# A change to a kernel

A Trainium2 kernel in Tile. Each change is traced through the code before it is run; then its result is given, and at the end why.

## The inputs

From the reference program:

~~~python
D_MODEL = 1024
BATCH = 1
SEQ = 512
DEPTH = 1
CHUNK = 64
EPS = 1e-6
D_A = D_MODEL
CONV_A = 3
D_B = D_MODEL
LRU_HEADS = 16
LRU_BW = D_B // LRU_HEADS
CONV_B = 4
LRU_C = 8.0
D_C = D_MODEL
RWKV_HEAD = 64
RWKV_HEADS = D_C // RWKV_HEAD
R_W = 64
R_A = 64
R_V = 32
R_G = 128
LNX_EPS = RWKV_HEAD * 1e-5
D_FF = 4 * D_MODEL
N_BRANCH = 3
COLS_A = 3 * D_A
COLS_B = 2 * D_B
COLS_GATE = N_BRANCH * D_MODEL
COLS_C = 3 * D_C + R_W + R_A + R_G
N_IN = COLS_A + COLS_B + COLS_GATE + COLS_C
DEPTH_2 = 2
GRID_W = 64
Q_BLOCK = 128
ROPE_THETA = 10000.0
MLA_HEADS = 8
MLA_Q_LORA = 512
MLA_KV_LORA = 256
MLA_NOPE = 64
MLA_ROPE = 32
MLA_V = 64
GQA_Q_HEADS = 8
GQA_KV_HEADS = 2
GQA_HEAD_DIM = 64
DIFF_HEADS = 8
DIFF_QK = 64
DIFF_V = 2 * DIFF_QK
REL_BUCKETS = 32
REL_MAX_DIST = 128
MOE_GROUPS = 4
MOE_EXPERTS_PER_GROUP = 8
MOE_EXPERTS = MOE_GROUPS * MOE_EXPERTS_PER_GROUP
MOE_TOP_K = 2
MOE_HIDDEN = 512
MOE_BLOCK = 128
AB_IN = sum(AB_SPLITS)
C_OUT = DIFF_HEADS * DIFF_V
def setup_inputs(seed=0):
    out = dict(first_inputs(seed))
    for name, value in second_inputs(seed + 1).items():
        if name != "x":
            out[name + "_2"] = value
    return out
def setup_inputs(seed=0):
    import zlib
    import numpy as np
    out = dict(_drawn_inputs(seed))
    spreads = {}
    factors = {'merge_b': 8.0,
     'lru_conv_b': 5.93,
     'lru_ba': 8.0,
     'lru_bi': 8.0,
     'rwkv_w2': 8.0,
     'rwkv_a0': 3.889,
     'rwkv_a2': 3.914,
     'rwkv_kk': 3.74,
     'rwkv_ka': 3.554,
     'rwkv_lnx_g': 3.142,
     'rwkv_lnx_b': 8.0,
     'norm_mix_2': 8.0,
     'norm_ffn_2': 4.076,
     'ab_q_a_norm_2': 8.0,
     'ab_w_qb_2': 3.135,
     'ab_kv_a_norm_2': 8.0,
     'ab_mla_qn_2': 8.0,
     'ab_mla_kn_2': 8.0,
     'ab_gqa_qn_2': 8.0,
     'ab_gqa_kn_2': 8.0,
     'c_qn_2': 8.0,
     'c_kn_2': 8.0,
     'c_lam_q1_2': 6.641,
     'c_lam_k1_2': 3.791,
     'c_lam_q2_2': 5.016,
     'c_lam_k2_2': 200.0,
     'c_subln_2': 8.0,
     'moe_b_group_2': 5.707,
     'moe_b_expert_2': 7.805}
    for name, (base, spread) in spreads.items():
        noise = np.random.default_rng([zlib.crc32(name.encode()), seed]).standard_normal(out[name].shape)
        drawn = base * np.exp(spread * noise) if base else spread * noise
        out[name] = __import__('jax').numpy.asarray(drawn.astype(out[name].dtype))
    for name, factor in factors.items():
        out[name] = (out[name] * factor).astype(out[name].dtype)
    return out
~~~

## The kernel

This version passes the check below. Parts that the changes do not touch are left out, as marked.

~~~python
import math
from contextlib import ExitStack
import numpy as np
import concourse.bass as bass
import concourse.tile as tile
from concourse import mybir
F32 = mybir.dt.float32
F32R = mybir.dt.float32r
I32 = mybir.dt.int32
AF = mybir.ActivationFunctionType
ALU = mybir.AluOpType
AX = mybir.AxisListType
PSUM = bass.MemoryType.PSUM
DRAM = bass.MemoryType.DRAM
P = 128
T = 512
D = 1024
NJ = D // P
# ... lines 19 to 78 left out
    return dict(ident=np.eye(P, dtype=np.float32))
# ... lines 80 to 89 left out
def split3(nc, hi, lo, full, eng_lo=None):
    nc.scalar.activation(hi, full, AF.Copy)
    (eng_lo or nc.vector).tensor_tensor(lo, full, hi.bitcast(F32), op=ALU.subtract)
# ... lines 93 to 96 left out
def row_squares(nc, K, ss, x, b, half, eng=None, junk=None):
# ... lines 98 to 102 left out
def inv_rms(nc, K, ss, b, n=D, eps=1e-6):
# ... lines 104 to 107 left out
    nc.gpsimd.tensor_tensor(r, v, K.mhalf, op=ALU.pow)
    return r
def sums(K, name):
    return K.small.tile([P, 4, 2], F32, tag="ss" + name, name="ss" + name)
# ... lines 112 to 126 left out
def plan(K, w, gate=None):
    K.plan += [(w[i], gate) for i in range(w.shape[0])]
def to_channels(nc, K, ps, xn, k):
    pt = ps.tile([P, T], F32, tag="mm", name="pt")
# ... lines 131 to 133 left out
def channels(nc, K, ps, xn, gain, shift=None, tmp=None):
    for k in range(NJ):
        pt = to_channels(nc, K, ps, xn, k)
# ... lines 137 to 151 left out
    K.chunks, K.n_chunks = g, 0
def first_block(tc, K, d, stage=9, dbg=None):
# ... lines 154 to 156 left out
    es2 = ExitStack()
# ... lines 158 to 168 left out
    hh, hl = K.hh, K.hl
# ... lines 170 to 178 left out
    V = lambda n, j: pv[:, VI[n] * NJ + j: VI[n] * NJ + j + 1]
# ... lines 180 to 186 left out
    ident = K.ident
# ... lines 188 to 239 left out
    K.plan, K.got = [(d["win"][i], None) for i in order], []
# ... lines 241 to 262 left out
    def side(g, wait=0):
        sides.append([g, wait])
    def shift(out, src, mu, om):
        nc.scalar.activation(out, src, AF.Copy, scale=om)
# ... lines 267 to 285 left out
    NB = 2
# ... lines 287 to 310 left out
        nc.gpsimd.tensor_tensor(r, r, K.mhalf.unsqueeze(1).to_broadcast([P, 4, 2]), op=ALU.pow)
# ... lines 312 to 319 left out
    def rkv(j, st):
# ... lines 321 to 362 left out
        def rest():
            rn = head_turn(rb)
            kk = ks
# ... lines 366 to 382 left out
            for hb in range(2):
# ... lines 384 to 386 left out
                for c8 in range(8):
# ... lines 388 to 390 left out
                    for h in range(2):
                        q = slice(64 * h, 64 * h + 64)
                        nc.tensor.matmul(pm[q, c8], bk[q, c].rearrange("p a l -> p (a l)"),
                                         ar[q, :, c], start=True, stop=True,
                                         tile_position=(64 * h, 64 * h))
# ... lines 396 to 400 left out
            for hb in range(2):
# ... lines 402 to 404 left out
                for c8 in range(8):
# ... lines 406 to 408 left out
                    for h in range(2):
                        q = slice(64 * h, 64 * h + 64)
                        nc.tensor.matmul(pb[q, c8], bk[q, c].rearrange("p a l -> p (a l)"), ident[q, q], start=True, stop=True,
                                         tile_position=(64 * h, 64 * h))
                nc.scalar.activation(BK[:, hb * 8:hb * 8 + 8], pb, AF.Copy)
            yield
            for hb in range(2):
# ... lines 416 to 418 left out
                for c8 in range(8):
# ... lines 420 to 422 left out
                    for h in range(2):
                        q = slice(64 * h, 64 * h + 64)
                        o = slice(64 * h + 32, 64 * h + 64)
                        nc.tensor.matmul(pb[o, c8], vs[q, c * L:(c + 1) * L], cen[q, q], start=True, stop=True,
                                         tile_position=(64 * h, 64 * h + 32))
# ... lines 428 to 439 left out
            for g in range(4):
                if g == 2:
                    yield
                for c4 in range(4):
                    c = 4 * g + c4
                    for h in range(2):
                        o2 = slice(64 * h + 32, 64 * h + 64)
                        nc.tensor.matmul(pb[h][32 * c4:32 * c4 + 32, g], MT[o2, c, 0:L], st["vz"][o2, c, jj], start=True, stop=True,
                                         tile_position=(64 * h + 32, 32 * c4))
# ... lines 449 to 464 left out
        at = tp.tile([2 * n, L, L], F32, tag="at", name="at", bufs=1)
# ... lines 466 to 507 left out
    def chain(st):
        Vz = st["vz"]
        u0 = None
        ys = [psx.tile([P, T], F32, tag="y", name="y") for _ in range(NB)]
        heads = [(jj, h, slice(64 * h, 64 * h + 64)) for jj in range(NB) for h in range(2)]
        for c in range(NCH):
            uv = Vz[:, c]
            if c:
                for jj, h, q in heads:
                    nc.tensor.matmul(psr[64 * h:64 * h + 32, 0, jj], st["MT"][jj][q, c, 0:L], u0[q, jj], start=True, stop=True,
                                     tile_position=(64 * h, 64 * h))
                uv = tp.tile([P, NB, 64], F32, tag="uv", name="uv")
                nc.vector.tensor_tensor(uv, psr[:, 0], Vz[:, c], op=ALU.add)
            if c < NCH - 1:
                for jj, h, q in heads:
                    nc.tensor.matmul(psr[q, 1, jj], st["BK"][jj][q, c], uv[q, jj], start=True, stop=True,
                                     tile_position=(64 * h, 64 * h))
# ... lines 525 to 536 left out
            u0 = un
        return ys
    gc, m_d = {}, set()
    def rwkv_out(j, st, y):
# ... lines 541 to 555 left out
        while j not in m_d:
            yield
        m_ = reload_m(j)
        while j not in gc:
            yield
        nc.vector.scalar_tensor_tensor(ysb, gc.pop(j), 1.0, ysb, op0=ALU.add, op1=ALU.mult)
        nc.gpsimd.tensor_tensor(m_, m_, ysb, op=ALU.add)
# ... lines 563 to 566 left out
    def reload_m(j):
        m_ = wtile("m")
# ... lines 569 to 588 left out
        for _ in range(3):
# ... lines 590 to 599 left out
    def abg(j):
# ... lines 601 to 634 left out
        m_ = wtile("m")
        nc.vector.scalar_tensor_tensor(m_, t, 1.0, ya, op0=ALU.add, op1=ALU.mult)
# ... lines 637 to 642 left out
        nc.gpsimd.tensor_tensor(m_, m_, hb, op=ALU.add)
# ... lines 644 to 651 left out
    def batch(b):
# ... lines 653 to 657 left out
        ys = chain(st)
# ... lines 659 to 675 left out
    for j, (tag, shape, bufs) in enumerate([("AM", [P, 4, P], 2)] * 2 + [("MV", [P, 2, 4, 64], 2)] * 2 + [("wc", [P, NCH, L + 1], 1), ("wi", [P, NCH, L + 1], 1)]):
# ... lines 677 to 688 left out
    K.grow = xp.tile([P, D], F32, name="grow")
    K.es_gm = ExitStack()
# ... lines 691 to 710 left out
        for _ in range(1 + n_tick[0] % 2):
# ... lines 712 to 754 left out
    def up(g):
        gh = gp.tile([P, G, T], F32R, tag="gh", name="gh")
        gl = gp.tile([P, G, T], F32R, tag="gl", name="gl")
        for q in range(G):
            wh, wl = weights(nc, K)
            tick()
            o = ps.tile([P, T], F32, tag="mm", name="o1")
            for k in range(NJ):
                need(K, k)
                c = slice(k * P, (k + 1) * P)
                mm3(nc, o, wh[:, c], wl[:, c], hh[:, k], hl[:, k], k == 0, k == NJ - 1)
            r = tp.tile([P, T], F32, tag="r", name="r")
            nc.scalar.activation(r, o, AF.Relu)
            nc.gpsimd.tensor_tensor(r, r, r, op=ALU.mult)
            split3(nc, gh[:, q], gl[:, q], r)
        return gh, gl
# ... lines 771 to 786 left out
    K.v1 = K.small.tile([P, 4], F32, tag="fv", name="v1", bufs=1)
# ... lines 788 to 798 left out
        for _ in mod_channels(nc, K, ps, xn, 0, 0, xnp):
# ... lines 800 to 818 left out
def lay_out_second(i):
# ... lines 820 to 828 left out
    mq, mk, gq, gk = (g(f"ab_{n}")[0] for n in ("mla_qn", "mla_kn", "gqa_qn", "gqa_kn"))
# ... lines 830 to 846 left out
def ada(tc, K, d, tp, ps):
# ... lines 848 to 850 left out
    th = K.small.tile([P, NJ], F32, tag="cth", name="cth")
# ... lines 852 to 856 left out
    K.norms = K.cg.tile([P, 4 * NJ], F32, name="norms")
    nc.sync.dma_start(K.norms, d["norms"])
    K.mod = []
    K.dgate = K.dram.tile([2, 2, D], F32, name="dgate")
    for l in range(2):
        mod = K.cg.tile([P, 6, NJ], F32, name=f"mod{l}")
        for q in range(6):
# ... lines 864 to 872 left out
            for h in range(2):
# ... lines 874 to 876 left out
                for k in range(4):
                    nc.tensor.transpose(o[:, k], acc[:, h * T + k * P:h * T + (k + 1) * P], K.ident)
# ... lines 879 to 882 left out
        K.mod.append(mod)
def mod_gain(nc, K, l, s):
    t = K.small.tile([P, NJ], F32, tag="mg", name="mg")
# ... lines 886 to 891 left out
    K.es_wp = ExitStack()
    K.wp = K.es_wp.enter_context(tc.tile_pool(name=f"wp{l}", bufs=2, side="right", reuse_waits="tile"))
# ... lines 894 to 919 left out
def tok_product(nc, K, psa, n, kper, nk, lhs, done=None):
    acc = [psa.tile([P, T], F32, tag="acc", name="acc")[:, :n] for _ in range(4)]
    for i in range(nk // kper):
        wh, wl = weights(nc, K)
        for b in range(4):
            t = slice(b * P, (b + 1) * P)
            for q in range(kper):
                k = i * kper + q
                ah, al = lhs(k)
                c = slice(q * n, (q + 1) * n)
# ... lines 930 to 937 left out
    nc.gpsimd.tensor_tensor(out, out, K.mhalf.to_broadcast(list(out.shape)), op=ALU.pow)
def residual(nc, K, psa, x, lhs, ss, side):
    n_ = [0]
    for half in range(2):
        c = slice(half * T, (half + 1) * T)
# ... lines 943 to 949 left out
def scores(nc, S, qT, kT, rows, t):
    kw = dict(tile_position=(rows.start, 0)) if rows.stop - rows.start <= 64 else {}
# ... lines 952 to 954 left out
def pipeline(n, stages):
    last = max(lag for lag, _ in stages)
# ... lines 957 to 960 left out
def attention_ab(tc, K, d, dbg=None):
# ... lines 962 to 974 left out
    hlhs = lambda k: (K.hh[:, k], K.hl[:, k])
# ... lines 976 to 980 left out
    for b, a in enumerate(tok_product(nc, K, psa, 512, 2, NJ, hlhs)):
        nc.scalar.activation(gq[:, b, 0:8].rearrange("p h e -> p (h e)"), a, AF.Copy)
    for b, a in enumerate(tok_product(nc, K, psa, 256, 4, NJ, hlhs)):
        nc.scalar.activation(gq[:, b, 8:12].rearrange("p (h q) e -> p h q e", q=2),
                             a[:, :128].rearrange("p (h e) -> p h e", e=64).unsqueeze(2).to_broadcast([P, 2, 2, 64]), AF.Copy)
        nc.scalar.activation(vg[:, b].rearrange("p h e -> p (h e)"), a[:, 128:], AF.Copy)
    def head_stats(t, nh, e, b, tag):
        sq = tp.tile([P, 16 * 96], F32, tag="sq", name="sq", bufs=1)[:, :nh * e]
        nc.scalar.activation(sq, t[:, b].rearrange("p h e -> p (h e)"), AF.Square)
        ss = K.small.tile([P, 16], F32, tag="nm", name="ss" + tag, bufs=4)[:, :nh]
        nc.vector.tensor_reduce(ss, sq.rearrange("p (h e) -> p h e", e=e), axis=AX.X, op=ALU.add)
        rr = K.small.tile([P, nh], F32, tag="rr" + tag, name="rr" + tag, bufs=4)
# ... lines 993 to 1017 left out
    for b, a in enumerate(tok_product(nc, K, psa, 512, 2, NJ, hlhs)):
        nc.scalar.activation(cq[:, b], a, AF.Copy)
        nc.scalar.activation(K.junk, cq[:, b], AF.Square, accum_out=st[:, 0, b:b + 1])
    for b, a in enumerate(tok_product(nc, K, psa, 288, 2, NJ, hlhs)):
        nc.scalar.activation(ckv[:, b], a, AF.Copy)
# ... lines 1023 to 1028 left out
    for k in range(6):
        src = cq[:, :, k * P:(k + 1) * P] if k < 4 else ckv[:, :, (k - 4) * P:(k - 3) * P]
        pt = ps.tile([P, T], F32, tag="mm", name="pt")
        for b in range(4):
            nc.tensor.transpose(pt[:, b * P:(b + 1) * P], src[:, b], K.ident)
        nc.scalar.activation(cth[:, k], pt, AF.Copy, scale=lng[:, k:k + 1])
        nc.vector.scalar_tensor_tensor(ctl[:, k], pt, lng[:, k:k + 1], cth[:, k].bitcast(F32), op0=ALU.mult, op1=ALU.subtract)
    r1 = K.small.tile([P, 16], F32, tag="nm", name="r1", bufs=4)[:, :4]
    nc.gpsimd.tensor_tensor(r1, K.v1, K.mhalf.to_broadcast([P, 4]), op=ALU.pow)
# ... lines 1038 to 1040 left out
    def heads_T(src, n, tag, scale, ps):
        pt = ps.tile([P, T], F32, tag="mm", name="ht")
        for b in range(4):
            nc.tensor.transpose(pt[:n, b * P:(b + 1) * P], src[:, b], K.ident)
        h = qt.tile([P, T], F32R, tag=tag + "h", name=tag + "h")
        lo = qt.tile([P, T], F32R, tag=tag + "l", name=tag + "l")
        nc.scalar.activation(h[:n], pt[:n], AF.Copy, scale=scale)
# ... lines 1048 to 1065 left out
    for i in range(2):
        for b, a in enumerate(tok_product(nc, K, psa, 384, 2, 4, clhs)):
            nc.scalar.activation(mq[:, b, 4 * i:4 * i + 4].rearrange("p h e -> p (h e)"), a, AF.Copy, scale=sr[:, 0, b:b + 1])
    for i in range(2):
        if i:
            prepare(0, ps)
        for b, a in enumerate(tok_product(nc, K, psa, 512, 2, 2, vlhs)):
            a4 = a.rearrange("p (h e) -> p h e", e=128)
            nc.scalar.activation(mq[:, b, 8 + 4 * i:12 + 4 * i, 0:64], a4[:, :, :64], AF.Copy, scale=sr[:, 1, b:b + 1])
            nc.scalar.activation(va[:, b, 4 * i:4 * i + 4], a4[:, :, 64:], AF.Copy, scale=sr[:, 1, b:b + 1])
# ... lines 1076 to 1084 left out
    def ahead(n):
# ... lines 1086 to 1097 left out
    def soft(n):
        u, b = n // 4, n % 4
        S = pss.tile([P, T], F32, tag="S", name="S")
        scores(nc, S, qTs[u], kTs[u], slice(64 * (u % 2), 64 * (u % 2) + 64) if u < 8 else slice(0, 96), slice(b * P, (b + 1) * P))
        nm = K.small.tile([P, 16], F32, tag="nm", name="nm", bufs=4)[:, 0:1]
        nc.vector.tensor_reduce(nm, S, axis=AX.X, op=ALU.max, negate=True)
        pr = prs[n] = pp.tile([P, T], F32, tag="pr", name="pr", bufs=4)
        s = K.small.tile([P, 1], F32, tag="s", name="s", bufs=4)
# ... lines 1106 to 1108 left out
    def turn(n):
# ... lines 1110 to 1112 left out
        pt = pst.tile([P, 4, P], F32, tag="mm", name="prT")
        for k in range(4):
            nc.tensor.transpose(pt[:, k], prs[n][:, k * P:(k + 1) * P], K.ident)
        if b % 2:
            nc.scalar.activation(PTs[u][:, :, b * P:(b + 1) * P], pt, AF.Copy)
        else:
            nc.vector.tensor_copy(PTs[u][:, :, b * P:(b + 1) * P], pt)
    def values(n):
# ... lines 1121 to 1124 left out
        for k in range(4):
            for i in range(2):
                v = vg[:, k, j // 2] if j < 4 else va[:, k, 2 * (j - 4) + i]
                nc.tensor.matmul(o[64 * i:64 * i + 64], v, PTs[2 * j + i][:, k], start=k == 0, stop=k == 3, tile_position=(0, 64 * i))
        j = (j + 4) % 8
        nc.scalar.activation(K.hh[:, j], o, AF.Copy)
        nc.vector.tensor_tensor(K.hl[:, j], o, K.hh[:, j].bitcast(F32), op=ALU.subtract)
    pipeline(64, [(0, ahead), (0, soft), (0, side), (3, turn), (4, values)])
    esB.close()
    es.close()
    K.es_gm.close()
    finish_mixer(tc, K, l, hlhs)
def plan_out(K, wo):
    for h in range(2):
        plan(K, wo[:, h], K.grow[:, h * T:(h + 1) * T])
def finish_mixer(tc, K, l, lhs):
    nc = tc.nc
    open_moe(tc, K, l)
    with tc.tile_pool(name=f"psao{l}", bufs=4, space=PSUM, reuse_waits="tile") as psa, \
            tc.tile_pool(name=f"pslo{l}", bufs=1, space=PSUM, reuse_waits="tile") as psl:
        K.ss = sums(K, "x")
        residual(nc, K, psa, K.x, lhs, K.ss, router(nc, K, l, psl))
    K.es_wp.close()
# ... lines 1148 to 1154 stand in the diff
    reset = np.tile((np.arange(4 * NE) % 4 != 0).astype(np.float32)[None], (P, 1))
    iota = np.tile(np.arange(256, dtype=np.float32)[None], (P, 1))
    sp = (np.arange(P, dtype=np.float32)[:, None] + 128 * np.arange(16, dtype=np.float32)[None])
    im8 = np.tile(np.arange(8, dtype=np.float32)[None] - 8, (P, 1))
    e64 = np.tile(64 * np.arange(NE, dtype=np.float32)[None], (P, 1))
    return dict(mo_t=np.ascontiguousarray(np.concatenate([tri, im8, e64, reset], 1)), mo_c=np.ascontiguousarray(np.concatenate([iota, sp], 1)))
def lay_out_moe(i):
    g = lambda n: np.asarray(i[n + "_2"])
    wr = []
    br = []
    for l in range(2):
        w = np.concatenate([g("moe_w_group")[l], g("moe_w_expert")[l].transpose(1, 0, 2).reshape(D, NE)], 1)
        w = np.concatenate([w, np.zeros((D, 28), w.dtype)], 1)
        wr.append(w.reshape(NJ, P, 64).transpose(1, 0, 2))
        br.append(np.concatenate([g("moe_b_group")[l], g("moe_b_expert")[l].reshape(NE)]))
    return dict(mo_wr=np.ascontiguousarray(np.stack(wr)), mo_br=np.ascontiguousarray(np.stack(br)),
                moe_w_up=g("moe_w_up"), moe_w_down=g("moe_w_down"))
def open_moe(tc, K, l):
    nc, d = tc.nc, K.d
    K.es_moe, K.es_ew = ExitStack(), ExitStack()
    K.cm = cm = K.es_moe.enter_context(tc.tile_pool(name=f"cm{l}", bufs=1, reuse_waits="tile"))
    K.ew = K.es_ew.enter_context(tc.tile_pool(name=f"ew{l}", bufs=K.new, reuse_waits="tile"))
# ... lines 1177 to 1180 left out
    K.moe = (load([P, 256 + 16], d["mo_c"], "mc"), load([P, NJ, 64], d["mo_wr"][l], "wr"), load([P, 36], d["mo_br"][l:l + 1].to_broadcast([P, 36]), "br"))
def router(nc, K, l, ps):
    mc, wr, br = K.moe
    V, S_ = nc.vector, nc.scalar
# ... lines 1185 to 1187 left out
    pl = [ps.tile([P, 4, 36], F32, tag="pl", name="pl", bufs=2) for _ in range(3)]
    part = K.cm.tile([P, 4, 36], F32, name="part")
    K.logits = le, lg = K.cm.tile([P, 4, NE], F32, name="le"), K.cm.tile([P, 4, 4], F32, name="lg")
    K.router = gain, shift, wr
    K.rows = K.cm.tile([P, 2, T], F32, name="rows")
# ... lines 1193 to 1198 left out
        V.tensor_tensor(br, br, o, op=ALU.add)
        V.tensor_tensor(wr, wr, gain.unsqueeze(2).to_broadcast([P, NJ, 64]), op=ALU.mult)
    def turn(half, b):
        pt = ps.tile([P, 4, P], F32, tag="x", name="pt", bufs=2)
        for k in range(4):
            nc.tensor.transpose(pt[:, k], x[:, b, half * T + k * P:half * T + k * P + P], K.ident)
        if half or b % 2:
            S_.activation(turned[b], pt, AF.Copy)
        else:
            V.tensor_copy(turned[b], pt)
    def mult(half, b):
        o = pl[half + b // 3 if half else 0][:, b]
        if half:
            nc.tensor.matmul(o, K.ident, part[:, b], start=True, stop=False)
        for k in range(4):
            nc.tensor.matmul(o, turned[b][:, k], wr[:, 4 * half + k, 0:36], start=half == 0 and k == 0, stop=k == 3)
        if half == 0 and b == 3:
            V.tensor_copy(part, pl[0])
# ... lines 1217 to 1219 left out
    def side(n):
# ... lines 1221 to 1228 left out
        if n >= 12:
            K.rr.append(inv_rms(nc, K, K.ss, n - 12))
# ... lines 1231 to 1241 left out
def moe(tc, K, d, l, dbg=None):
# ... lines 1243 to 1251 left out
    px = pool(f"px{l}", 2, space=PSUM, side="left")
    pu = pool(f"pu{l}", 1, space=PSUM, side="left")
    pd = pool(f"pd{l}", 1, space=PSUM, side="left")
    gk = pool(f"gk{l}", 2)
    t1 = pool1(f"mt{l}")
    V, G_, S_ = nc.vector, nc.gpsimd, nc.scalar
# ... lines 1258 to 1264 left out
    hlv = K.hl.rearrange("p k t -> p (k t)").rearrange("p (b f) -> p b f", f=D)
    def modulate(eng, out, src, k):
        if eng is S_:
            S_.activation(out, src, AF.Identity, scale=gain[:, k:k + 1], bias=shift[:, k:k + 1])
# ... lines 1269 to 1271 left out
    for b in range(4):
        for h in range(2):
            c = slice(h * T, (h + 1) * T)
            if b < 2:
                G_.tensor_scalar(hhv[:, b, c], x[:, b, c], rr[b], 0.0, op0=ALU.mult, op1=ALU.add)
            else:
                S_.activation(hhv[:, b, c], x[:, b, c], AF.Copy, scale=rr[b])
            if b < 2:
                V.scalar_tensor_tensor(hlv[:, b, c], x[:, b, c], rr[b], hhv[:, b, c].bitcast(F32), op0=ALU.mult, op1=ALU.subtract)
            else:
                t = t1.tile([P, T], F32, tag="tab", name="lo")
                G_.tensor_scalar(t, x[:, b, c], rr[b], 0.0, op0=ALU.mult, op1=ALU.add)
                G_.tensor_tensor(hlv[:, b, c], t, hhv[:, b, c].bitcast(F32), op=ALU.subtract)
# ... lines 1285 to 1294 left out
        V.tensor_reduce(mx, v, axis=AX.X, op=ALU.max)
        q = tl(m, n)
        V.tensor_tensor(q, v, bc(mx.unsqueeze(2), m, n), op=ALU.is_equal)
        V.tensor_tensor(q, q, bc(im8[:, :n].unsqueeze(1), m, n), op=ALU.mult)
        mn = tl(m)
        V.tensor_reduce(mn, q, axis=AX.X, op=ALU.min)
# ... lines 1301 to 1307 left out
    V.tensor_tensor(ohs, oh1, oh2, op=ALU.add)
# ... lines 1309 to 1314 left out
    pc = px.tile([P, 5, NE], F32, tag="c", name="pc")
# ... lines 1316 to 1319 left out
    for i, oh in enumerate((oh1, oh2)):
        V.tensor_tensor(A[:, i].rearrange("p b (g e) -> p b g e", e=8), v4(oh), og, op=ALU.mult)
    far, sl_ = tl(NE, 4), tl(NE, 4)
    V.tensor_scalar(far, rank, float(CAP), BIG, op0=ALU.is_ge, op1=ALU.mult)
    V.tensor_tensor(sl_, rank, bc(e64.unsqueeze(2), NE, 4), op=ALU.add)
    V.tensor_tensor(far, far, sl_, op=ALU.add)
    prod = tl(2, 4, NE)
    slot, slot2 = tl(2, 4, keep=True), tl(2, 4, keep=True)
    by = lambda t: bc(t.rearrange("p e b -> p b e").unsqueeze(1), 2, 4, NE)
    V.tensor_tensor(prod, A, by(far), op=ALU.mult)
    V.tensor_reduce(slot, prod, axis=AX.X, op=ALU.add)
    def gather(g, xe):
        Gm = gk.tile([P, 4, 256], F32R, tag="Gm", name="Gm", bufs=1)
        sg = slot
        if g:
            sg = K.small.tile([P, 2, 4], F32, tag="sg", name="sg")
            V.tensor_scalar(sg, slot2, -256.0 * g, None, op0=ALU.add)
        for b in range(4):
            V.tensor_scalar(Gm[:, b], iota, sg[:, 0, b:b + 1], None, op0=ALU.is_equal)
        for b in range(4):
            V.scalar_tensor_tensor(Gm[:, b], iota, sg[:, 1, b:b + 1], Gm[:, b].bitcast(F32), op0=ALU.is_equal, op1=ALU.add)
        yield
        for k2 in range(4):
            t = gk.tile([P, 2, 256], F32, tag=f"xe{k2}", name="xe", bufs=1)
            o = px.tile([P, 2, 256], F32, tag="x", name="xg")
            for i in range(2):
                c = slice((2 * k2 + i) * P, (2 * k2 + i + 1) * P)
                for b in range(4):
                    nc.tensor.matmul(o[:, i], hhv[:, b, c], Gm[:, b], start=b == 0, stop=False)
                    nc.tensor.matmul(o[:, i], hlv[:, b, c], Gm[:, b], start=False, stop=b == 3)
            for i in range(2):
                modulate(S_ if i else V, t[:, i], o[:, i], 2 * k2 + i)
            xe.append(t)
            yield
    def load_e(src, e, i):
        t = ew.tile([P, 2, D], F32, tag="ew", name="ew")
        rows = slice(2 * i * P, (2 * i + 2) * P)
        if isinstance(e, int):
            nc.sync.dma_start(t, src[l, e, rows].rearrange("(k p) f -> p k f", p=P))
        else:
            nc.sync.dma_start(t, src[l, bass.ds(e, 1), rows].rearrange("o (k p) f -> p (o k) f", p=P))
        return t
    def pair_experts(q):
        if 2 * q < FIXED:
            return 2 * q, 2 * q + 1
        return [nc.values_load(seat[0:1, e:e + 1], engines=(mybir.EngineType.SP,), min_val=0, max_val=NE - 1) for e in (2 * q, 2 * q + 1)]
    late = []
    def up(q, es2, xe, step=lambda i: None):
        held = []
        c0 = (q % 2) * P
        o = [pu.tile([P, T], F32, tag=f"u{h}", name=f"u{h}") for h in range(2)]
        for i in range(4):
            step(i)
            ws = [load_e(d["moe_w_up"], e, i) for e in es2]
# ... lines 1374 to 1380 stand in the diff
                        s = slice(64 * z, 64 * z + 64)
                        nc.tensor.matmul(o[h][s], xe[i][:, kk, c0 + 64 * z:c0 + 64 * z + 64], ws[z][:, kk, h * T:(h + 1) * T],
                                         start=k == 0, stop=k == NJ - 1, tile_position=(0, 64 * z))
        return o, held
    ge = tl(4, 4)
    V.tensor_tensor(ge, lg, bc(gmx.unsqueeze(2), 4, 4), op=ALU.subtract)
    S_.activation(ge, ge, AF.Exp)
    gs = tl(4)
    V.tensor_reduce(gs, ge, axis=AX.X, op=ALU.add)
    e2 = tl(4, 4)
    V.tensor_tensor(e2, m2.rearrange("p (b g) -> p b g", g=4), m1.rearrange("p (b g) -> p b g", g=4), op=ALU.subtract)
    V.tensor_tensor(e2, e2, ohg, op=ALU.mult)
    d2 = tl(4)
    V.tensor_reduce(d2, e2, axis=AX.X, op=ALU.add)
    S_.activation(d2, d2, AF.Exp)
    gate = tl(2, 4, keep=True)
    V.scalar_tensor_tensor(gs, d2, 1.0, gs, op0=ALU.add, op1=ALU.mult)
    V.reciprocal(gate[:, 0], gs)
    V.tensor_tensor(gate[:, 1], gate[:, 0], d2, op=ALU.mult)
    rows, grow = K.rows, gp.tile([P, 2, T], F32, name="grow")
    def turned(src, q):
        o = px.tile([P, T], F32, tag="c", name="rowt")
        for b in range(4):
            nc.tensor.matmul(o[:, b * P:(b + 1) * P], src[:, q, b:b + 1].to_broadcast([P, P]), K.ident, start=True, stop=True)
        return o
    def turn(n, src, q, dst):
        o = turned(src, q)
        if n % 2:
            S_.activation(dst, o, AF.Copy)
# ... lines 1410 to 1414 left out
    def past():
        pn = px.tile([P, NE], F32, tag="c", name="pn")
# ... lines 1417 to 1421 left out
        V.tensor_reduce(top, mine, axis=AX.X, op=ALU.max)
        V.scalar_tensor_tensor(mine, mine, top, e64, op0=ALU.is_equal, op1=ALU.mult)
        V.tensor_reduce(es, mine, axis=AX.X, op=ALU.max)
        V.tensor_scalar(mine, e64, es, None, op0=ALU.is_equal)
        V.tensor_scalar(top, es, -1.0, float(CAP * MORE), op0=ALU.mult, op1=ALU.add)
        V.tensor_scalar(seats, mine, top, None, op0=ALU.mult)
        V.tensor_tensor(seats[:, MORE:MORE + 1], seats[:, MORE:MORE + 1], top, op=ALU.subtract)
        V.tensor_tensor(prod, A, bc(seats.unsqueeze(1).unsqueeze(1), 2, 4, NE), op=ALU.mult)
        move = tl(2, 4)
        V.tensor_reduce(move, prod, axis=AX.X, op=ALU.add)
        V.tensor_tensor(slot2, slot, move, op=ALU.add)
        V.tensor_tensor(seats, seats, e64, op=ALU.add)
        V.tensor_scalar(seat, seats, 1.0 / CAP, None, op0=ALU.mult)
        nb = tl(NE)
        V.tensor_scalar(nb, cnt, float(CAP), None, op0=ALU.is_gt)
# ... lines 1437 to 1439 left out
        V.tensor_tensor(nbm, nb, mine, op=ALU.mult)
        V.tensor_reduce(own, nbm, axis=AX.X, op=ALU.max)
        V.tensor_scalar(own, own, 1.0, None, op0=ALU.max)
        V.tensor_tensor(nb, nb, nbm, op=ALU.subtract)
        inc = tl(NE)
        V.tensor_tensor_scan(inc, nb, nb, 0.0, op0=ALU.add, op1=ALU.bypass)
        V.tensor_scalar(inc, inc, own, None, op0=ALU.add)
        exc = tl(NE)
        V.tensor_tensor(exc, inc, nb, op=ALU.subtract)
        V.tensor_scalar(mine, mine, -1.0, 1.0, op0=ALU.mult, op1=ALU.add)
        V.tensor_tensor(exc, exc, mine, op=ALU.mult)
# ... lines 1451 to 1454 left out
        V.tensor_reduce(tabr, tab, axis=AX.X, op=ALU.add)
# ... lines 1456 to 1461 left out
        V.tensor_tensor(sl_, rank, bc(exc.unsqueeze(2), NE, 4), op=ALU.add)
        V.tensor_scalar(far, rank, float(CAP), BIG, op0=ALU.is_lt, op1=ALU.mult)
        V.tensor_tensor(sl_, sl_, far, op=ALU.subtract)
        V.tensor_tensor(prod, A, by(sl_), op=ALU.mult)
        V.tensor_reduce(oslot, prod, axis=AX.X, op=ALU.add)
    g2b = K.grow
    gate_rows(nc, K, g2b, l, 1)
    xe = []
    rows0 = gather(0, xe)
# ... lines 1471 to 1474 left out
            past()
            for q in range(2):
                turn(q, slot2, q, rows[:, q])
        if i == 2:
            for q in range(2):
                turn(q + 1, gate, q, grow[:, q])
    hidden = up(0, pair_experts(0), xe, step)
    es1.close()
    sp64 = K.cm.tile([P, 1], F32, name="sp64")
    V.tensor_copy(sp64[0:64], sp[0:64, 0:1])
    V.tensor_scalar(sp64[64:128], sp[64:128, 0:1], -64.0, None, op0=ALU.add)
    keep = dict(sp64=sp64, oslot=oslot, orow=rows, grow=grow, iota=iota, sp=sp, g2b=g2b, tabi=tabi, hhv=hhv, hlv=hlv, modulate=modulate)
    wk = pool(f"wk{l}", 2)
    def slots_of(rows, places, GT, tmp, gs1):
        for i in range(2):
            V.scalar_tensor_tensor(tmp, rows[i], places, grow[:, i], op0=ALU.is_equal, op1=ALU.mult, accum_out=gs1[:, i:i + 1])
# ... lines 1491 to 1507 stand in the diff
            pass
        pt = px.tile([P, 4, P], F32, tag="x", name="aT")
# ... lines 1510 to 1516 stand in the diff
            for kk in range(2):
                k = 2 * i + kk
                for h in range(2):
                    for z in range(2):
# ... lines 1521 to 1533 stand in the diff
                for z in range(2):
                    nc.tensor.matmul(u[a][64 * z:64 * z + 64], xo[:, k], held[k // 2][:, k % 2, a * T + z * 256:a * T + z * 256 + 256],
                                     start=k == 0, stop=k == NJ - 1, tile_position=(0, 64 * z))
# ... lines 1537 to 1572 stand in the diff
                y = wk.tile([P, T], F32, tag="sl", name="y", bufs=1)
# ... lines 1574 to 1590 stand in the diff
    with tc.manual_schedule(engines={mybir.EngineType.PE}):
        for q in range(NE // 2):
            ahead, then = [], xe
            if q % 2 and q < NE // 2 - 1:
# ... lines 1595 to 1610 stand in the diff
    es.close()
    K.es_ew.close()
    overflow(tc, K, d, l, keep | dict(xo=xo))
    es_g.close()
    if l == 0:
        open_wp(tc, K, 1)
    K.es_moe.close()
def gather_more(nc, K, og, iota, hhv, hlv, modulate, xo, new_gm, new_xr, new_ps):
    V, S_ = nc.vector, nc.scalar
    Gm = new_gm()
    for b in range(4):
        V.tensor_scalar(Gm[:, b], iota[:, :64], og[:, 0, b:b + 1], None, op0=ALU.is_equal)
    for b in range(4):
        V.scalar_tensor_tensor(Gm[:, b], iota[:, :64], og[:, 1, b:b + 1], Gm[:, b].bitcast(F32), op0=ALU.is_equal, op1=ALU.add)
    for h in range(2):
        o = new_ps()
        for b in range(4):
            for i, w in enumerate((hhv, hlv)):
                nc.tensor.matmul(o[:64], Gm[:, b], w[:, b, h * T:(h + 1) * T], start=b == 0 and i == 0, stop=b == 3 and i == 1)
        xr = new_xr()[:64]
        S_.activation(xr, o[:64], AF.Copy)
        o = new_ps().rearrange("p (c e) -> p c e", e=P)[:, :, :64]
        for c in range(4):
            nc.tensor.transpose(o[:, c], xr[:, c * P:(c + 1) * P], K.ident[:64, :64])
        for c in range(4):
            modulate(V if h else S_, xo[:, 4 * h + c], o[:, c], 4 * h + c)
def overflow(tc, K, d, l, k_):
    nc = tc.nc
    V, G_, S_ = nc.vector, nc.gpsimd, nc.scalar
    x = K.x
    oslot, orow, grow, iota, sp, g2b, tabi, hhv, hlv = (k_[n] for n in ("oslot", "orow", "grow", "iota", "sp", "g2b", "tabi", "hhv", "hlv"))
    xe = k_["xo"]
# ... lines 1643 to 1650 left out
    def block(it):
        with tc.tile_pool(name=f"ow{l}", bufs=6, reuse_waits="tile") as ow, \
                tc.tile_pool(name=f"ok{l}", bufs=1, reuse_waits="tile") as wk, \
                tc.tile_pool(name=f"op{l}", bufs=2, space=PSUM, reuse_waits="tile") as ps, \
                tc.tile_pool(name=f"oq{l}", bufs=1, space=PSUM, reuse_waits="tile") as pq:
# ... lines 1656 to 1661 left out
            sg = wk.tile([P, 2, 4], F32, name="sg")
            V.tensor_scalar(sg, oslot, sp64[:, 1:2], None, op0=ALU.subtract)
            gather_more(nc, K, sg, iota, hhv, hlv, modulate, xe, lambda: wk.tile([P, 4, 64], F32R, name="Gm"),
                        lambda: wk.tile([P, T], F32, tag="xr", name="xr", bufs=2), lambda: pq.tile([P, T], F32, tag="y", name="xg"))
            for q in range(2):
                o = pq.tile([P, T], F32, tag="y", name="rowt")
                for b in range(4):
                    nc.tensor.matmul(o[:, b * P:(b + 1) * P], oslot[:, q, b:b + 1].to_broadcast([P, P]), K.ident, start=True, stop=True)
                V.tensor_copy(orow[:, q], o)
            spq = wk.tile([P, 1], F32, name="spq")
            V.tensor_tensor(spq, sp64[:, 0:1], sp64[:, 1:2], op=ALU.add)
            gs = wk.tile([P, 2], F32, name="gs")
            GT = wk.tile([P, T], F32R, name="GT")
            tm = wk.tile([P, T], F32, name="tm")
            for i in range(2):
                V.scalar_tensor_tensor(tm, orow[:, i], spq, grow[:, i], op0=ALU.is_equal, op1=ALU.mult, accum_out=gs[:, i:i + 1])
            V.tensor_tensor(gs[:, 0:1], gs[:, 0:1], gs[:, 1:2], op=ALU.add)
            V.tensor_scalar(tm, orow[:, 0], spq, None, op0=ALU.is_equal)
            V.scalar_tensor_tensor(GT, orow[:, 1], spq, tm, op0=ALU.is_equal, op1=ALU.add)
            u = [pq.tile([P, T], F32, tag=f"u{a}", name=f"u{a}")[:, :256] for a in range(2)]
            for i in range(4):
                w = load_e(d["moe_w_up"], i)
                for kk in range(2):
                    k = 2 * i + kk
                    for a in range(2):
                        for z in range(2):
                            nc.tensor.matmul(u[a][64 * z:64 * z + 64], xe[:, k], w[:, kk, a * T + z * 256:a * T + z * 256 + 256],
                                             start=k == 0, stop=k == NJ - 1, tile_position=(0, 64 * z))
            sl = wk.tile([P, 256], F32, name="sl")
            S_.activation(sl, u[0], AF.Silu)
            V.scalar_tensor_tensor(sl, u[1], gs[:, 0:1], sl, op0=ALU.mult, op1=ALU.mult)
            pt = ps.tile([P, 2, P], F32, tag="x", name="aT")
            for c in range(2):
                nc.tensor.transpose(pt[:, c], sl[:, c * P:(c + 1) * P], K.ident)
            aT = wk.tile([P, 2, P], F32, name="aT")
            S_.activation(aT, pt, AF.Copy)
            y = pq.tile([P, T], F32, tag="y", name="y")
            for i in range(2):
                w = load_e(d["moe_w_down"], i)
                for kk in range(2):
                    for z in range(2):
                        nc.tensor.matmul(y[64 * z:64 * z + 64], aT[:, kk, 64 * i:64 * i + 64], w[:, kk, z * T:(z + 1) * T],
                                         start=i == 0 and kk == 0, stop=i == 1 and kk == 1, tile_position=(0, 64 * z))
            ys = wk.tile([P, T], F32, name="ys")
            yh = wk.tile([P, T], F32R, name="yh")
            yl = wk.tile([P, T], F32R, name="yl")
            for h in range(2):
                q = slice(64 * h, 64 * h + 64)
                V.tensor_tensor(ys[q], y[q], g2b[q, h * T:(h + 1) * T], op=ALU.mult)
            split3(nc, yh, yl, ys)
            for b in range(4):
                for h in range(2):
                    q = slice(64 * h, 64 * h + 64)
                    o = ps.tile([P, T], F32, tag="c", name="cb", bufs=3)
                    t = GT[q, b * P:(b + 1) * P]
                    nc.tensor.matmul(o, t, yh[q], start=True, stop=False, tile_position=(64 * h, 0))
                    nc.tensor.matmul(o, t, yl[q], start=False, stop=True, tile_position=(64 * h, 0))
                    c = slice(h * T, (h + 1) * T)
# ... lines 1720 to 1747 left out
def bias_rows(tc, K, d, wtile, ps):
    nc = tc.nc
    drf = K.dram.tile([8, NR], F32, name="drf")
    K.drb = K.dram.tile([8, P, NR], F32, name="drb")
    rb = wtile("rb_")
    nc.sync.dma_start(rb[:32, :8], d["rel_bias"])
    for h in range(2):
        c = slice(h * T, (h + 1) * T)
# ... lines 1756 to 1758 left out
        nc.tensor.matmul(o[:8], rb[:32, :8], oh[:32], start=True, stop=True, tile_position=(0, 0))
# ... lines 1760 to 1762 left out
def c_constants(nc, K, d, tp):
    V, S_ = nc.vector, nc.scalar
# ... lines 1765 to 1775 left out
    S_.activation(ls, ls, AF.Exp)
    nlam = K.cg.tile([P, 1], F32, name="nlam")
    V.scalar_tensor_tensor(nlam, ls[:, 1:2], -LAMBDA_INIT, ls[:, 0:1], op0=ALU.add, op1=ALU.subtract)
    K.cc = gains, sub, nlam
def mixer_c(tc, K, d, dbg=None):
    nc = tc.nc
    V, G_, S_ = nc.vector, nc.gpsimd, nc.scalar
# ... lines 1783 to 1796 left out
    hlhs = lambda k: (K.hh[:, k], K.hl[:, k])
    with tc.tile_pool(name="cxn", bufs=1, reuse_waits="tile") as xp:
# ... lines 1799 to 1804 left out
        for _ in mod_channels(nc, K, ps, xn, l, 0, xp):
            pass
# ... lines 1807 to 1811 left out
    def heads_T(src, tag, g, ps):
        pt = ps.tile([P, T], F32, tag="mm", name="ht")
        for b in range(4):
            nc.tensor.transpose(pt[:, b * P:(b + 1) * P], src[:, b], K.ident)
        h = qt.tile([P, T], F32R, tag=tag + "h", name=tag + "h")
        lo = qt.tile([P, T], F32R, tag=tag + "l", name=tag + "l")
        S_.activation(h, pt, AF.Copy, scale=g)
        V.scalar_tensor_tensor(lo, pt, g, h.bitcast(F32), op0=ALU.mult, op1=ALU.subtract)
        return h, lo
    st = {}
    def prepare(h, ps):
        gi = h // 4
        e = slice(h % 4 * 128, h % 4 * 128 + 128)
# ... lines 1825 to 1832 left out
        c.rs = K.small.tile([P, 4, 2], F32, tag="rs", name="rs", bufs=3)
        c.A = {}
    for gi in range(2):
        for wi, nm in ((0 + gi, "q"), (2 + gi, "k"), (4 + gi, "v")):
# ... lines 1837 to 1839 left out
            for b, a in enumerate(tok_product(nc, K, psa, T, 2, NJ, hlhs)):
                if b % 2 or nm != "v":
                    S_.activation(t[:, b], a, AF.Copy)
# ... lines 1843 to 1847 left out
                S_.activation(sq, t[:, b], AF.Square)
                ss = K.small.tile([P, 8], F32, tag="css", name="css")
                V.tensor_reduce(ss, sq.rearrange("p (h e) -> p h e", e=64), axis=AX.X, op=ALU.add)
                rr = K.small.tile([P, 8], F32, tag="crr", name="crr", bufs=10)
                pow_rows(nc, K, ss, 64, 1e-6, rr)
                later.append((t[:, b].rearrange("p (h e) -> p h e", e=64), rr))
            while len(later) > (0 if nm == "v" else 4):
                tv, rr = later.pop(0)
                G_.tensor_tensor(tv, tv, rr.unsqueeze(2).to_broadcast([P, 8, 64]), op=ALU.mult)
# ... lines 1857 to 1864 left out
    def ahead(n):
        if n % 4 == 2 and n // 4 < 7:
            prepare(n // 4 + 1, pst)
    def soft(n):
        c, b = st[n // 4], n % 4
        t = slice(b * P, (b + 1) * P)
        pr = []
        sm = K.small.tile([P, 2], F32, tag="sm", name="sm", bufs=4)
        for s in range(2):
            S = pss.tile([P, T], F32, tag="S", name="S")
            scores(nc, S, c.qT, c.kT, slice(64 * s, 64 * s + 64), t)
            p = pp.tile([P, T], F32, tag=f"p{s}", name=f"p{s}", bufs=3)
            mx = K.small.tile([P, 1], F32, tag="mx", name="mx", bufs=6)
            V.tensor_tensor_reduce(p, S, c.Tb[:, 384 - P * b:896 - P * b], 1.0, -3.0e38, ALU.add, ALU.max, mx)
            G_.tensor_scalar(mx, mx, -1.0, 0.0, op0=ALU.mult, op1=ALU.add)
            S_.activation(p, p, AF.Exp, bias=mx, accum_out=sm[:, s:s + 1])
            pr.append(p)
        V.reciprocal(c.rs[:, b], sm)
        rho = K.small.tile([P, 1], F32, tag="rho", name="rho", bufs=4)
        V.scalar_tensor_tensor(rho, c.rs[:, b, 1:2], sm[:, 0:1], nlam, op0=ALU.mult, op1=ALU.mult)
        c.A[b] = pp.tile([P, T], F32, tag="A", name="A", bufs=3)
        V.scalar_tensor_tensor(c.A[b], pr[1], rho, pr[0], op0=ALU.mult, op1=ALU.add)
    def turn(n):
# ... lines 1888 to 1891 left out
        for k in range(4):
            nc.tensor.transpose(pt[:, k], c.A[b][:, k * P:(k + 1) * P], K.ident)
        S_.activation(c.PT[:, :, b * P:(b + 1) * P], pt, AF.Copy)
    def values(n):
# ... lines 1896 to 1902 left out
        ss = K.small.tile([P, 4], F32, tag="oss", name="oss")
        sq = tp.tile([P, T], F32, tag="sq", name="osq")
        c.on = tp.tile([P, 4, P], F32, tag="on", name="on")
        S_.activation(c.on, o, AF.Copy)
        for b in range(4):
            S_.activation(sq[:, b * P:(b + 1) * P], c.on[:, b], AF.Square, scale=c.rs[:, b, 0:1], accum_out=ss[:, b:b + 1])
        rr = K.small.tile([P, 4], F32, tag="orr", name="orr")
        pow_rows(nc, K, ss, 128, 1e-6, rr)
        V.tensor_tensor(rr, rr, c.rs[:, :, 0], op=ALU.mult)
        G_.tensor_tensor(c.on, c.on, rr.unsqueeze(2).to_broadcast([P, 4, P]), op=ALU.mult)
    def finish(n):
# ... lines 1914 to 1917 left out
        for b in range(4):
            nc.tensor.transpose(pt[:, b * P:(b + 1) * P], st[h].on[:, b], K.ident)
# ... lines 1920 to 1932 left out
def program(tc, d, out):
    nc = tc.nc
    with ExitStack() as es:
# ... lines 1936 to 1942 left out
        K.ident = cg.tile([P, P], F32, name="ident")
# ... lines 1944 to 1949 left out
        K.hl = hp.tile([P, NJ, T], F32R, name="hl")
# ... lines 1951 to 1972 left out
~~~

## The check

Each version is built for the chip and then run in the instruction-level simulator with its race detector on. The run must end, and the outputs must be finite and agree with the reference within bounds. A version can fail by a data race, a semaphore race, a deadlock, NaN or inf, wrong values, a read of memory that it has not written, or a refusal by the build. The simulator fills memory that was never written with NaN and refuses most reads of bytes that still belong to an earlier tile. Tile gives a tile its slot at its first write; tiles of one tag take their slots in the order in which the code first writes them, while other ready work may be reordered; a deadlock over slots is found when the kernel is built.

## Change 1, to the kernel above

~~~diff
--- before.py
+++ after.py
@@ -1148,7 +1148,7 @@
 NE = 32
 CAP = 64
 FIXED = 4
-MORE = 31
+MORE = 29
 BIG = 1.0e6
 def moe_constants():
     tri = (np.arange(P)[:, None] < np.arange(P)[None, :]).astype(np.float32) - 1
@@ -1374,7 +1374,7 @@
             held.append(ws[1])
             for kk in range(2):
                 k = 2 * i + kk
-                if 1 < k < 7 and late:
+                for _ in range(min(len(late), 2 if len(late) > 8 else 1) if 1 < k < 7 else 0):
                     late.pop(0)()
                 for h in range(2):
                     for z in range(2):
@@ -1491,17 +1491,18 @@
         V.tensor_tensor(gs1[:, 0:1], gs1[:, 0:1], gs1[:, 1:2], op=ALU.add)
         V.tensor_scalar(tmp, rows[0], places, None, op0=ALU.is_equal)
         V.scalar_tensor_tensor(GT, rows[1], places, tmp, op0=ALU.is_equal, op1=ALU.add)
-    def pair(q, xe, between, more=None):
+    def pair(q, xe, between):
+        here = q == MORE // 2
         es2 = pair_experts(q)
         gs1 = K.small.tile([P, 2], F32, tag="gs1", name="gs1")
         GT = wk.tile([P, T], F32R, tag="GT", name="GT")
         aT = wk.tile([P, 4, P], F32, tag="aT", name="aT", bufs=1)
         tmp = wk.tile([P, T], F32, tag="sl", name="tmp", bufs=1)
         slots_of((rows[:, 0], rows[:, 1]), sp[:, q:q + 1], GT, tmp, gs1)
-        o, held = up(q, es2, xe) if q else hidden
+        u, held = up(q, es2, xe) if q else hidden
         sl = wk.tile([P, T], F32, tag="sl", name="sl", bufs=1)
-        S_.activation(sl, o[0], AF.Silu)
-        V.scalar_tensor_tensor(sl, o[1], gs1[:, 0:1], sl, op0=ALU.mult, op1=ALU.mult)
+        S_.activation(sl, u[0], AF.Silu)
+        V.scalar_tensor_tensor(sl, u[1], gs1[:, 0:1], sl, op0=ALU.mult, op1=ALU.mult)
         while late:
             late.pop(0)()
         for _ in between:
@@ -1510,7 +1511,7 @@
         for k in range(4):
             nc.tensor.transpose(pt[:, k], sl[:, k * P:(k + 1) * P], K.ident)
         S_.activation(aT, pt, AF.Copy)
-        down = more(held) if more else None
+        extra = more_up(held, m_[1]) if here else None
         o = [pd.tile([P, T], F32, tag=f"d{h}", name=f"d{h}") for h in range(2)]
         for i in range(2):
             ws = [load_e(d["moe_w_down"], e, i) for e in es2]
@@ -1521,13 +1522,16 @@
                         s = slice(64 * z, 64 * z + 64)
                         nc.tensor.matmul(o[h][s], aT[:, k, s], ws[z][:, kk, h * T:(h + 1) * T],
                                          start=k == 0, stop=k == 3, tile_position=(0, 64 * z))
-            if down:
-                down(i, ws[1])
-        return GT, o
-    def more(held):
-        gs = K.small.tile([P, 2], F32, tag="gs1", name="gso")
-        GT = m_["GT"] = gk.tile([P, T], F32R, tag="xe0", name="GTo", bufs=1)
+            held.append(ws[1])
+        if here:
+            combine_more(m_[0], more_down(extra, held[4:]))
+        combine(GT, o)
+    def more_slots():
+        gs = K.small.tile([P, 2], F32, tag="gso", name="gso", bufs=1)
+        GT = gk.tile([P, T], F32R, tag="Gm", name="GTo", bufs=1)
         slots_of([turned(oslot, q) for q in range(2)], sp64, GT, wk.tile([P, T], F32, tag="sl", name="tmo", bufs=1), gs)
+        return GT, gs
+    def more_up(held, gs):
         u = [pu.tile([P, T], F32, tag=f"u{a}", name=f"uo{a}")[:, :256] for a in range(2)]
         for k in range(NJ):
             for a in range(2):
@@ -1537,36 +1541,39 @@
         sl = wk.tile([P, T], F32, tag="sl", name="slo", bufs=1)[:, :256]
         S_.activation(sl, u[0], AF.Silu)
         V.scalar_tensor_tensor(sl, u[1], gs[:, 0:1], sl, op0=ALU.mult, op1=ALU.mult)
-        aT = gk.tile([P, 2, P], F32, tag="xe1", name="aTo", bufs=1)
-        ws = []
-        def down(i, w):
-            ws.append(w)
-            if i == 0:
-                pt = px.tile([P, 4, P], F32, tag="x", name="aTo")[:, :2]
-                for c in range(2):
-                    nc.tensor.transpose(pt[:, c], sl[:, c * P:(c + 1) * P], K.ident)
-                S_.activation(aT, pt, AF.Copy)
-                m_["y"] = pu.tile([P, T], F32, tag="u0", name="yo")
-                return
-            y = m_["y"]
-            for i, w in enumerate(ws):
-                for kk in range(2):
-                    for z in range(2):
-                        nc.tensor.matmul(y[64 * z:64 * z + 64], aT[:, kk, 64 * i:64 * i + 64], w[:, kk, z * T:(z + 1) * T],
-                                         start=i == 0 and kk == 0, stop=i == 1 and kk == 1, tile_position=(0, 64 * z))
-        return down
-    m_ = {}
-    def more_out():
-        y = gk.tile([P, T], F32, tag="xe1", name="ys", bufs=1)
-        yh = gk.tile([P, T], F32R, tag="xe2", name="yho", bufs=1)
-        yl = gk.tile([P, T], F32R, tag="xe3", name="ylo", bufs=1)
+        return sl
+    def more_down(sl, ws):
+        pt = px.tile([P, 4, P], F32, tag="x", name="aTo")[:, :2]
+        for c in range(2):
+            nc.tensor.transpose(pt[:, c], sl[:, c * P:(c + 1) * P], K.ident)
+        aT = wk.tile([P, 2, P], F32, tag="aTo", name="aTo", bufs=1)
+        S_.activation(aT, pt, AF.Copy)
+        y = pu.tile([P, T], F32, tag="u0", name="yo")
+        for i, w in enumerate(ws):
+            for kk in range(2):
+                for z in range(2):
+                    nc.tensor.matmul(y[64 * z:64 * z + 64], aT[:, kk, 64 * i:64 * i + 64], w[:, kk, z * T:(z + 1) * T],
+                                     start=i == 0 and kk == 0, stop=i == 1 and kk == 1, tile_position=(0, 64 * z))
+        return y
+    def combine_more(GT, o):
+        y = wk.tile([P, T], F32, tag="sl", name="yo", bufs=1)
+        yhl = [wk.tile([P, T], F32R, tag="y" + n, name="yo" + n, bufs=1) for n in "hl"]
         for h in range(2):
             q = slice(64 * h, 64 * h + 64)
-            V.tensor_tensor(y[q], m_["y"][q], g2b[q, h * T:(h + 1) * T], op=ALU.mult)
-        split3(nc, yh, yl, y)
-        return yh, yl
-    def combine(GT, o, also=None):
-        yhl, extra = [], []
+            V.tensor_tensor(y[q], o[q], g2b[q, h * T:(h + 1) * T], op=ALU.mult)
+        split3(nc, *yhl, y, eng_lo=G_)
+        def part(b):
+            ob = [px.tile([P, T], F32, tag="c", name="cb") for _ in range(2)]
+            for i in range(2):
+                for h in range(2):
+                    q = slice(64 * h, 64 * h + 64)
+                    nc.tensor.matmul(ob[h], GT[q, b * P:(b + 1) * P], yhl[i][q], start=i == 0, stop=i == 1, tile_position=(64 * h, 0))
+            for h in range(2):
+                c = slice(h * T, (h + 1) * T)
+                V.tensor_tensor(x[:, b, c], x[:, b, c], ob[h], op=ALU.add)
+        late.extend(lambda b=b: part(b) for b in range(4))
+    def combine(GT, o):
+        yhl = []
         def part(h, b):
             c = slice(h * T, (h + 1) * T)
             if b == 0:
@@ -1574,17 +1581,10 @@
                 yhl[:] = (wk.tile([P, T], F32R, tag="y" + n, name="y" + n, bufs=1) for n in "hl")
                 V.tensor_tensor(y, o[h], g2b[:, c], op=ALU.mult)
                 split3(nc, *yhl, y, eng_lo=G_)
-                if also and h == 0:
-                    extra[:] = also()
             t = GT[:, b * P:(b + 1) * P]
             ob = px.tile([P, T], F32, tag="c", name="cb")
             nc.tensor.matmul(ob, t, yhl[0], start=True, stop=False)
-            nc.tensor.matmul(ob, t, yhl[1], start=False, stop=not extra)
-            if extra:
-                q = slice(64 * h, 64 * h + 64)
-                t = m_["GT"][q, b * P:(b + 1) * P]
-                for i in range(2):
-                    nc.tensor.matmul(ob, t, extra[i][q], start=False, stop=i == 1, tile_position=(64 * h, 0))
+            nc.tensor.matmul(ob, t, yhl[1], start=False, stop=True)
             V.tensor_tensor(x[:, b, c], x[:, b, c], ob, op=ALU.add)
         late.extend(lambda h=h, b=b: part(h, b) for h in range(2) for b in range(4))
     xo = wg
@@ -1595,16 +1595,12 @@
                 then = []
                 ahead = gather(q // 2 + 1, then)
                 next(ahead)
-            here = q == MORE // 2
             if q == 8:
                 gather_more(nc, K, oslot, iota, hhv, hlv, modulate, xo, lambda: gk.tile([P, 4, 256], F32R, tag="Gm", name="Gmo", bufs=1)[:, :, :64],
                             lambda: wk.tile([P, T], F32, tag="sl", name="xro", bufs=1), lambda: px.tile([P, T], F32, tag="x", name="xgo"))
-            combine(*pair(q, xe, [] if here else ahead, more if here else None), more_out if here else None)
-            if here:
-                while late:
-                    late.pop(0)()
-            for _ in ahead:
-                pass
+            if q == MORE // 2:
+                m_ = more_slots()
+            pair(q, xe, ahead)
             xe = then
         while late:
             late.pop(0)()
~~~

### Trace

**Step 1. The hunks in order.**
- `MORE = 31` becomes 29. This sets the seat-shift constants and `q == MORE // 2`, which moves from trip 15 to trip 14.
- `up`: the drain of `late` becomes two closures per `k` when `len(late) > 8`, else one, for `1 < k < 7`.
- `pair`: `here` is computed inside; `o` is renamed `u`; `between` is always `ahead`.
- `pair`: `more_up(held, m_[1])` replaces `more(held)`. `held` also collects the down weights. `combine_more` and `combine` are called at the end.
- `more_slots`: `GTo` moves from tag `xe0` to tag `Gm` in `gk`; `gs` gets its own tag `gso`, bufs=1.
- `more_down`: `aT` moves to the new `wk` tag `aTo` (1 KiB per partition); `y` is in `pu` tag `u0`.
- `combine_more`: `yo` in `wk` tag `sl`, `yoh`/`yol` in tags `yh`/`yl`, PSUM tag `c`; four closures are appended to `late`.
- `combine`: the extra matmuls go; eight closures remain.
- Main loop: `more_slots()` at q = 14; the forced drain after `here` is removed.

**Step 2. MORE = 29.** Does the extra expert still sit on the second half of its pair? `pair_experts(14)` loads seats 28 and 29, so `held.append(ws[1])` keeps seat 29. The seat algebra (`float(CAP * MORE)`, `seats[:, MORE:MORE + 1]`) uses the same name. Lines 1437 to 1461 are partly left out, but every printed use follows the constant. Column `sp[:, 14:15]` is in range of 16.

**Step 3. `xe` and the gathers.** Trip 13 is odd and below 15, so it starts `gather(7)`, and `pair(13)` exhausts it through `for _ in between`. Trip 14 has `ahead = []` and `then = xe`, so trips 14 and 15 both use group 7. Trip 15 fails `q < NE // 2 - 1` and starts none. No gather is lost by removing `for _ in ahead: pass`.

**Step 4. `GTo` in tag `Gm`.** This tag has one slot. The last `Gm` reader is a matmul of `gather(7)`, written in trip 13, before `more_slots()` in trip 14. No later tile asks for tag `Gm`, so `GTo` may live into trip 15. `[P, T]` is 2 KiB inside a 4 KiB slot.

**Step 5. `more_slots` operands.** `turned` fills two tiles of `px` tag `c`, which has two slots. Both are read by `slots_of` before any closure asks for another. Each vector instruction there has one PSUM tensor input (`rows[i]`) with `grow[:, i]` in SBUF, which is within the limit of one PSUM tensor input that the Trainium skill's PSUM page gives for VectorE. `m_` is assigned before `pair(14)` reads `m_[1]`.

**Step 6. Trip 14's PSUM.** `more_up` takes `u0` and `u1` after `u[0]` and `u[1]` have been consumed into `sl`. `yo` takes `u0` after `slo` has read it, and is consumed in `combine_more`. The next `u0` is `up(15)`, later in the code. Nothing crosses.

**Step 7. Tag `sl`, trip 13 to 14.** It has one slot. In `pair(14)`, `late` holds eight closures from trip 13: (0,0) to (0,3), (1,0) to (1,3). For k = 2 to 6 the length goes 8, 7, 6, 5, 4, so one is popped each time and indices 0 to 4 are gone. Both `b == 0` closures, indices 0 and 4, run inside `up`. The three left, (1,1) to (1,3), run in the `while late` after `sl` is written, and take no `sl` tile. The sequence is `tmo`, `tmp`, `y`, `y`, `sl`, `slo`, `yo`, each finished by earlier-written code before the next is needed.

**Step 8. `late` after trip 14.** The flush empties `late` before `combine_more` runs. `combine_more` then appends four and `combine` eight: twelve. Indices 0–3 are `combine_more` parts, 4–7 are (0,0)–(0,3), 8–11 are (1,0)–(1,3). The old code drained everything after `here`; that drain is gone.

**Step 9. Drain in `up(15)`.** Does the doubled rate bring index 8 inside `up`?
- k=2: length 12, two popped, 10 left.
- k=3: length 10, two popped, 8 left.
- k=4: length 8, not above 8, one popped, 7 left.
- k=5: one popped, 6 left.
- k=6: one popped, 5 left.

Seven are popped, indices 0 to 6. Left are (0,3), (1,0), (1,1), (1,2), (1,3). Closure (1,0) has `b == 0`.

**Step 10. What the leftover does.** `pair(15)` writes `sl` with `S_.activation(sl, u[0], AF.Silu)` and the following multiply, so `sl` holds the only slot. Then `while late: late.pop(0)()` reaches (1,0). It asks for `y = wk.tile([P, T], F32, tag="sl", name="y", bufs=1)` and writes it with `V.tensor_tensor(y, o[h], g2b[:, c], op=ALU.mult)`. That write needs the slot of `sl`.

The slot is released only after `nc.tensor.transpose(pt[:, k], sl[:, k * P:(k + 1) * P], K.ident)`, which is written below the drain. Could the transposes go ahead? The loop stands in `tc.manual_schedule(engines={mybir.EngineType.PE})`, so TensorE keeps the written order. Closure (1,0)'s `nc.tensor.matmul(ob, t, yhl[0], ...)` precedes the transposes, and `yhl` comes from `split3` of that `y`.

The ring is: `y` waits for the slot, the slot waits for the transposes, the transposes stand behind the matmul, and the matmul waits for `y`. It does not depend on timing or data.

**Step 11. Remaining places.** `yh`/`yl`: the `combine_more` readers (indices 0–3) are written before (0,0) takes those slots. `combine_more.part` uses two `c` slots, one per row tile, so two row tiles do not share a bank. `aTo` is written before `more_down` reads it. The SBUF total cannot be formed, as other pools are left out; `wk` growth is 1 KiB.

**Step 12. Weighing.** The certain fault is the slot cycle on tag `sl` in trip 15, present on every schedule that keeps the PE order and found while the kernel is built. Steps 2 to 6 and 11 give no earlier fault. The forecast is a deadlock.

Verdict before the run: it deadlocks (chance of passing: 4 in 100).

### Result

The version deadlocked.

~~~text
DeadlockException: Deadlock detected!
Tile y_17588 (needed by I-17591, InstTensorTensor from kernel.py::1582) is waiting for a slot of tag 'sl' of pool 'wk0' (bufs=1); all of that tag's slots are held by sl_17581.
If the tiles on a line above must be live at the same time, raise bufs= for their tag or give some of them another tag.
  line 1965, in kernel: with tile.TileContext(nc) as tc:
~~~

## Trying a fix

Steps 9 and 10 found this fault: `y_17588`, written at line 1582, is closure (1,0)'s, and `sl_17581` is trip 15's. The drain must pop nine of twelve closures within `up`, yet one of eight per `k`; extra slots would spend unknown SBUF space.

~~~diff
--- before.py
+++ after.py
@@ -1375,5 +1375,5 @@
             for kk in range(2):
                 k = 2 * i + kk
-                for _ in range(min(len(late), 2 if len(late) > 8 else 1) if 1 < k < 7 else 0):
+                for _ in range(min(len(late), 2 if len(late) > 10 - k else 1) if 1 < k < 7 else 0):
                     late.pop(0)()
                 for h in range(2):
~~~

Twelve closures now go 12, 10, 8, 6, 4, 3 over k = 2 to 6, so index 8 runs before `sl` is written. Eight still go 8, 7, 6, 5, 4, 3, and ordinary trips keep their order. No tile grows. The risk is a second fault hidden behind the deadlock: `aTo` space, `MORE = 29` in left-out lines, or a race. The printed orders show none, so a pass is likely. Chance of passing: 86 in 100.

The patched version passed the check.

The run confirms that the patched version builds and agrees with the reference; it was not run on a chip. The patch cures the fault for the check: it changes only the drain count, keeps the special pair in trip 14 and gives up no part of the change. "must pop nine" is too strong: flushing `late` before `S_.activation(sl, u[0], AF.Silu)` would also clear the queue in time.

## Why change 1 failed

A single-slot tag allows the next first write only when the last reader of the current tile can run without it. The rule is in the code and the message; the message does not name the PE order that closes the ring. Before the change the special pair was the last trip, 15, its `combine` appended eight closures, and they were drained right after, so twelve were never queued.

On a chip. The build stops while the instructions are being ordered, so no program exists and nothing reaches a chip.

The trace in hindsight. Steps 9 and 10 decided it, with step 8's order of the closures. Step 5 is loose: in `slots_of` the sum of the two `gs1` columns reads no PSUM, and the last `scalar_tensor_tensor` pairs `rows[1]` with `tmp`, not `grow[:, i]`; its conclusion of at most one PSUM tensor input still holds. The passing run of the patched version settles the doubts about `GTo` in tag `Gm`, the added `aTo` tile, the reuse of `u0` and the unseen lines behind the seat arithmetic in step 2: none of them fails the check. The trace did not examine the `ew` slots that `held` keeps through trip 14, whose count `K.new` is not printed; the patched version passes with the same code there. No second fault showed.

To carry over. When a change lengthens a queue of deferred closures or alters its drain rate, recount by hand which closures are left at each later flush. Check that none of them first-writes a tag whose slots are all held by tiles with a read written after that flush, where that read must wait for the closure's own work, as it does on an engine kept in written order that runs both.
